# A change to a kernel

A Trainium2 kernel in raw Bass. Each change is traced through the code before it is run; then its result is given, and at the end why.

## The inputs

From the reference program:

~~~python
D_MODEL = 1024
BATCH = 1
SEQ = 256
DEPTH = 2
N_MIXERS = 2
N_A = (DEPTH + 1) // 2
N_B = DEPTH // 2
EPS = 1e-6
A_HEADS = 4
A_DQK = D_MODEL // 8
A_DV = D_MODEL // 4
A_CHUNK = 64
A_TOK = 2 * A_HEADS * A_DQK + 2 * A_HEADS * A_DV + 2 * A_HEADS
B_HEADS = 16
B_KV_HEADS = 2
B_GROUP = B_HEADS // B_KV_HEADS
B_HD = D_MODEL // 16
B_WINDOW = 128
B_BLOCK = 128
B_TOK = (B_HEADS + 2 * B_KV_HEADS) * B_HD
ROT_DIM = B_HD // 4
ROPE_THETA = 500000.0
N_MEM = 256
M_HEADS = 4
M_HD = D_MODEL // 8
M_Q = M_HEADS * M_HD
A_IN = A_TOK + M_Q
B_IN = B_TOK + M_Q
A_OUT = A_HEADS * A_DV + M_Q
B_OUT = B_HEADS * B_HD + M_Q
D_FF = 256 * ((8 * D_MODEL // 3 + 255) // 256)
DEPTH_2 = 1
CHUNK = 64
SSD_EXPAND = 2
SSD_INNER = SSD_EXPAND * D_MODEL
SSD_HEAD_DIM = 64
SSD_HEADS = SSD_INNER // SSD_HEAD_DIM
SSD_GROUPS = 4
SSD_HPG = SSD_HEADS // SSD_GROUPS
SSD_STATE = 128
SSD_CONV = 4
SSD_XBC = SSD_INNER + 2 * SSD_GROUPS * SSD_STATE
SCONV_DIM = D_MODEL
SCONV_K = 3
def setup_inputs(seed=0):
    out = dict(first_inputs(seed))
    for name, value in second_inputs(seed + 1).items():
        if name != "x":
            out[name + "_2"] = value
    return out
def setup_inputs(seed=0):
    import zlib
    import numpy as np
    out = dict(_drawn_inputs(seed))
    spreads = {}
    factors = {'mem_norm_g': 8.0,
     'ffn2_norm_g': 2.892,
     'xa_q_norm_g': 8.0,
     'xa_k_norm_g': 8.0,
     'a_h_norm_g': 3.782,
     'b_q_norm_g': 8.0,
     'b_k_norm_g': 8.0,
     'b_sinks': 200.0,
     'ssd_conv_b_2': 30.692,
     'norm_mix_w_2': 3.495,
     'd_skip_2': 57.0,
     'ssd_norm_w_2': 41.845,
     'norm_ffn_w_2': 5.353}
    for name, (base, spread) in spreads.items():
        noise = np.random.default_rng([zlib.crc32(name.encode()), seed]).standard_normal(out[name].shape)
        drawn = base * np.exp(spread * noise) if base else spread * noise
        out[name] = __import__('jax').numpy.asarray(drawn.astype(out[name].dtype))
    for name, factor in factors.items():
        out[name] = (out[name] * factor).astype(out[name].dtype)
    return out
~~~

## The kernel

This version passes the check below. Parts that the changes do not touch are left out, as marked.

~~~python
from contextlib import ExitStack
import concourse.bass as bass
import numpy as np
from concourse import mybir
F32 = mybir.dt.float32
F32R = mybir.dt.float32r
I32 = mybir.dt.int32
ALU = mybir.AluOpType
ACT = mybir.ActivationFunctionType
AXX = mybir.AxisListType.X
P = 128
T = 256
D = 1024
# ... lines 14 to 16 left out
RING = 3
UNIT = 2048
EPS = 1e-6
# ... lines 20 to 25 left out
SETS = {"lnexp": "natural_log_exp_and_others", "silu": "silu_and_others", "exp": "exp_and_others"}
# ... lines 27 to 34 left out
    def at(self, step):
        return self.known[step] if self.known else 1
def plan_units():
    first, opens = {}, []
    def add(name, pattern):
        first[name] = len(opens)
        opens.extend(c == "g" for c in pattern)
# ... lines 42 to 64 left out
def build(nc, a, out, known=None):
    U, OPENS = plan_units()
    NU = len(OPENS)
    fills = [sum(OPENS[v] for v in range(u + 1) if v % RING == u % RING) for u in range(NU)]
    counts = {e: Count((known or {}).get(e)) for e in ("vec", "act", "pe", "pool", "root")}
    vec, act_, pe_, pool_, root_ = (counts[e] for e in ("vec", "act", "pe", "pool", "root"))
    with ExitStack() as ctx:
        def sb(name, shape, dt=F32):
            return ctx.enter_context(nc.sbuf_tensor(name, shape, dt))
        def sem(name):
            return ctx.enter_context(nc.semaphore(name))
        w_raw = sb("w_raw", [P, RING, UNIT])
        w_hi = sb("w_hi", [P, RING, UNIT], F32R)
        w_lo = sb("w_lo", [P, RING, UNIT], F32R)
# ... lines 79 to 81 left out
        y_hi = sb("y_hi", [P, 16, T], F32R)
        y_lo = sb("y_lo", [P, 16, T], F32R)
        rstd = sb("rstd", [P, T])
        r2 = sb("r2", [P, T])
        norms = sb("norms", [P, 12])
        ssq, rn_v, rn_y, rn_t, rcol = norms[:, 0:4], norms[:, 4:6], norms[:, 6:8], norms[:, 8:10], norms[:, 10:12]
        ident = sb("ident", [P, P])
        ones = sb("ones", [P, P])
        cols = sb("cols", [P, 3, P])
# ... lines 91 to 103 left out
        small = sb("small", [P, 64])
# ... lines 105 to 107 left out
        ps = ctx.enter_context(nc.psum_tensor("ps", [P, 8, 512], F32))
        STAT = 7
# ... lines 110 to 113 left out
        rows = tiles(KB(44, 1.5), P)
        pos = KB(39, 1).bitcast(I32)
        sq_out = tiles(KB(0, 8), D)
        gate_s, h_s = tiles(KB(8, 2)), tiles(KB(10, 2))
        memin = tiles(KB(24, 8), D)
        fin_gain, x_gain, yout = KB(12, 4), tiles(KB(16, 8), D), tiles(KB(24, 8), D)
        w_landed = [sem(f"w_landed{s}") for s in range(RING)]
        w_rounded = sem("w_rounded")
        w_split = sem("w_split")
        w_used = sem("w_used")
# ... lines 124 to 130 stand in the diff
        fin_loaded = sem("fin_loaded")
        x_new = sem("x_new")
        xh_ready, xl_ready = sem("xh_ready"), sem("xl_ready")
        squared, stat_done = sem("squared"), sem("stat_done")
        rs_vec, rs_act = sem("rs_vec"), sem("rs_act")
        ffn_gu, ffn_silu, ffn_h, ffn_ht, ffn_hh, ffn_hl = (sem(n) for n in ("ffn_gu", "ffn_silu", "ffn_h", "ffn_ht", "ffn_hh", "ffn_hl"))
        vec_done, act_done, pe_done, pool_done = (sem(n) for n in ("vec_done", "act_done", "pe_done", "pool_done"))
        def g_src(w, c):
            v = w.rearrange("(k p) c -> p k c", p=P)[:, :, bass.ds(c, 256)]
            return v[:, 0:4], v[:, 4:8]
# ... lines 141 to 143 left out
        FFNS = [(a["ffn1_w_in"][0], a["ffn1_w_in"][0], FF, a["ffn1_w_out"][0]), (a["ffn2_w_in"][0], a["ffn2_w_in"][0], FF, a["ffn2_w_out"][0]),
                (a["ffn1_w_in"][1], a["ffn1_w_in"][1], FF, a["ffn1_w_out"][1]), (a["ffn2_w_in"][1], a["ffn2_w_in"][1], FF, a["ffn2_w_out"][1]),
                (a["w_gate_2"][0], a["w_up_2"][0], 0, a["w_down_2"][0])]
        def gu_src(f, half, i):
            gate, up, at, _ = FFNS[f]
# ... lines 149 to 153 left out
        vec_rows = []
# ... lines 155 to 172 left out
        vector("b_q", a["b_q_norm_g"], 1)
        vector("b_k", a["b_k_norm_g"], 1)
        vector(tuple(f"sconv_w{k}" for k in range(3)), m128(a["sconv_w_2"][0]), 24)
# ... lines 176 to 182 stand in the diff
        PHASES = [("mem", "mem", None), ("ffn0", "ffn0", None), ("mixa", "mix0", 0.5), ("ffn1", "ffn1", 1.0),
                  ("ffn2", "ffn2", 0.5), ("mixb", "mix1", 0.5), ("ffn3", "ffn3", 1.0), ("ssd", "ssd", 0.5),
                  ("ffn4", "ffn4", 0.5),
                  ("final", "final", 1.0)]
        MIXES = [p[0] for p in PHASES if not p[0].startswith("ffn")]
# ... lines 188 to 193 stand in the diff
            return ps[:, 2 * half + tt, :]
        def turn_bank(n, k):
            name = PHASES[n][0]
            if n == 1:
                return k // 2
            if name.startswith("ffn"):
                return 6 + k // 2 % 2
            return (4 + (U[{"ssd": "dt"}.get(name, name)] + 2) % RING, STAT)[k // 2 % 2]
        def block_of(n, k):
            return ps[:, turn_bank(n, k), (k % 2) * T:(k % 2) * T + T]
        def normed_of(n):
            return (xg_hi, xg_lo) if n else (y_hi, y_lo)
        nth = {int(p[0][3:]): k for k, p in enumerate(q for q in PHASES if q[0].startswith("ffn"))}
# ... lines 207 to 274 left out
        def bank(u):
            return 4 + u % RING
        def wide(ap, n=2):
            return ap.unsqueeze(1).broadcast_to([ap.shape[0], n, ap.shape[1]])
# ... lines 279 to 288 stand in the diff
                    sp.wait_ge(w_split, u - RING + 1 + 6 * i)
                raw = w_raw[:, u % RING, :]
                for j, part in enumerate(src):
                    if split_cols:
# ... lines 293 to 299 stand in the diff
                    for half in range(2):
                        load(v + half, gu_src(f, half, i), n, split_cols=True)
                gate_up(u, 0)
                for i in (1, 2):
                    gate_up(u + 3 * i - 1, i)
                    load(u + 3 * i + 1, down_src(f, i - 1))
                if f == 4:
                    sp.dma_start(fin_gain, a["final_norm_w_2"].partition_broadcast(P)).then_inc(fin_loaded, 16)
                with sp.Fori(0, (NI - 3) // 2) as n:
                    for j in range(2):
                        i, v = 3 + j, u + 8 + 3 * j
                        gate_up(v, 2 * n + i, n)
# ... lines 312 to 318 stand in the diff
                for j in range(2):
                    sp.dma_start(gate_bias[:, j:j + 1], a["a_gate_b"][0][4 * j:4 * j + 4].unsqueeze(1)).then_inc(loaded, 16)
                for dst, src in ((dt_bias, a["dt_bias_2"]), (a_log, a["a_log_2"])):
                    sp.dma_start(dst, src[0].unsqueeze(1)).then_inc(loaded, 16)
                for dst, src in ((sinks[:, :], a["b_sinks"]), (d_all, a["d_skip_2"]), (pos, a["positions"])):
                    sp.dma_start(dst, src[0].partition_broadcast(P)).then_inc(loaded, 16)
# ... lines 325 to 331 stand in the diff
            def mixa():
                for j, c in enumerate([A_GATES] + [256 * k for k in range(12)][:4] + [D + 256 * k for k in range(4)]
                                      + [A_TOK, A_TOK + 256] + [2 * D + 256 * k for k in range(4)]):
                    load(U["mixa"] + j, g_src(a["a_w_in"][0], c))
                for j in range(6):
                    load(U["mixa_out"] + j, d_src(a["a_w_out"][0], 256 * j))
# ... lines 338 to 342 left out
            def ssd():
# ... lines 344 to 364 left out
                for j in range(4):
                    load(U["sproj"] + j, g_src(a["w_sconv_proj_2"][0], 256 * j))
                for j in range(4):
                    load(U["w_o"] + j, d_src(a["w_o_2"][0], 256 * j))
            for name, _, _ in PHASES:
                if name.startswith("ffn"):
# ... lines 371 to 384 stand in the diff
            pool.memset(rows[:, :, :], 0.0).then_inc(pool_done, pool_("rows 0"))
            pool.memset(ones[:, :], 1.0).then_inc(pool_done, pool_("ones"))
            pool.memset(ident[:, :], 0.0).then_inc(pool_done, pool_("ident 0"))
            pool.wait_ge(pool_done, pool_.at("ident 0"))
            pool.affine_select(out=ident[:, :], in_=ident[:, :], compare_op=ALU.not_equal, fill=1.0, base=0,
                               pattern=[[-1, P]], channel_multiplier=1).then_inc(pool_done, pool_("ident"))
            def fill(dst, name, steps):
                pool.memset(dst, 0.0).then_inc(pool_done, pool_(name + " 0"))
                for j, (view, value, base, pattern, compare) in enumerate(steps):
                    pool.wait_ge(pool_done, pool_.at(f"{name} {j}"))
# ... lines 395 to 431 left out
            def ssd():
                def squares(i):
                    pool.wait_ge(act_done, act_.at(f"S zsq {i}"))
                    if i < 4:
                        pool.wait_ge(pool_done, pool_.at(f"S s {(7, 15, 15, 23)[i]}"))
# ... lines 437 to 439 left out
                    pool.tensor_tensor(s_zsq[:, i % 4], z[:, 0], z[:, 1], ALU.add).then_inc(pool_done, pool_(f"S zsq {i}"))
# ... lines 441 to 443 left out
                    for i in {14: (0,), 15: (1,), 18: (2, 3), 21: (4, 5), 22: (6, 7)}.get(c, ()):
                        squares(i)
# ... lines 446 to 461 stand in the diff
                for k in range(4 * half_, 4 * half_ + 4):
                    act.wait_ge(turned, 2 * n + half_ + 1)
# ... lines 464 to 470 stand in the diff
                    act.wait_ge(x_new, 4 * (n - 2) + tt + 3)
                act.activation(sq_out[:, tt], (x if n else memin)[:, tt], ACT.Square, accum_out=ssq[:, tt:tt + 1]).then_inc(squared, 1)
            def norm(n, gain, u):
                round_(u + 1)
                high(n, gain, 0)
                round_(u + 2)
# ... lines 477 to 486 stand in the diff
                act.activation(y, y, ACT.Exp, scale=-0.5).then_inc(rs_act, 1)
            def ffn(f, n, gain):
                u = U[f"ffn{f}"]
                if f:
                    norm(n, gain, u)
# ... lines 492 to 537 left out
                    step(u + 8 + 6 * (bodies - 1), NI - 2, 1)
                    step(u + 11 + 6 * (bodies - 1), NI - 1, 0)
            def mem(n, gain):
# ... lines 541 to 559 stand in the diff
                for j in range(2):
                    evacuated(u + j)
                    q = xq[:, 2 * j:2 * j + 2]
                    act.activation(xsq[:, 2 * j:2 * j + 2], q, ACT.Square).then_inc(act_done, act_(f"{tag} xsq {j}"))
                    act.activation(q, q, ACT.Identity, scale=gain_qk[:, layer:layer + 1]).then_inc(act_done, act_(f"{tag} xq {j}"))
            def mem_exps(tag, p):
                act.wait_ge(vec_done, vec.at(f"{tag} m -max"))
                for h in range(4):
                    for tt in range(2):
                        c = 2 * h + tt
                        act.activation(p[:, c], ps[:, h, tt * T:tt * T + T], ACT.Exp, scale=m_r[:, c:c + 1], bias=m_stat[:, c:c + 1],
                                       accum_out=m_sum[:, c:c + 1]).then_inc(act_done, act_(f"{tag} m exp {c}"))
# ... lines 572 to 580 left out
            def mixa(n, gain):
# ... lines 582 to 625 left out
                def tanh(j):
                    evacuated(u + 11 + j)
                    act.activation(a_o[:, 2 * j:2 * j + 2], a_o[:, 2 * j:2 * j + 2], ACT.Tanh,
                                   scale=0.5).then_inc(act_done, act_(f"A tanh {j}"))
                def high(j):
                    act.wait_ge(vec_done, vec.at(f"A y {j}"))
                    act.activation(y_hi[:, 2 * j:2 * j + 2], a_h[:, 2 * j:2 * j + 2], ACT.Copy).then_inc(act_done, act_(f"A hi {j}"))
# ... lines 633 to 648 left out
            def mixb(n, gain):
# ... lines 650 to 681 left out
                def exps(b):
                    act.wait_ge(vec_done, vec.at(f"B sink {b}"))
                    for h in range(4 * b, 4 * b + 4):
                        for blk, (lo, hi) in enumerate(BLOCKS):
                            s = b_s[:, h % 8, lo:hi]
                            act.activation(s, s, ACT.Exp, scale=b_r[:, blk, h:h + 1], bias=b_stat[:, 1, h, blk:blk + 1],
                                           accum_out=b_stat[:, 2, h, blk:blk + 1]).then_inc(act_done, act_(f"B exp {h} {blk}"))
# ... lines 689 to 713 left out
            def ssd(n, gain):
# ... lines 715 to 729 left out
                def tap(c, at):
                    q = 2 * (c % 2)
                    evacuated(U["bc"] + at)
                    for t in range(2):
                        act.activation(s_cv[:, q + t], s_in[:, q + t], ACT.Identity, scale=col("conv_w3", conv_tile(c) + t),
                                       bias=col("conv_b", conv_tile(c) + t)).then_inc(act_done, act_(f"S tap {c} {t}"))
# ... lines 736 to 744 left out
                def exps(j):
                    use("exp")
                    for h in range(4 * j, 4 * j + 4):
                        if h % 2 == 0:
                            act.wait_ge(vec_done, vec.at(f"S seg {h}"))
                            for i in (h, h + 1):
                                act.activation(s_e[:, i % 6, P:2 * P], half(i % 4 // 2, i)[:, P:], ACT.Exp,
                                               bias=bias_col[:, 64 + i:65 + i]).then_inc(act_done, act_(f"S e {i} 1"))
# ... lines 753 to 794 left out
                for j in range(4):
# ... lines 796 to 802 left out
                    for t in range(2):
                        act.activation(tiles(sc_v[:, q])[:, t], tiles(sc_prod[:, q])[:, t], ACT.Identity,
                                       scale=col("sconv_w2", 2 * j + t)).then_inc(act_done, act_(f"S stap {j} {t}"))
                conv_high(3)
                for j in range(4):
                    round_(U["sproj"] + j + 2)
                    act.wait_ge(vec_done, vec.at(f"S merged {j}"))
                    act.activation(xg_hi[:, 2 * j:2 * j + 2], s_merged[:, 2 * j:2 * j + 2], ACT.Copy).then_inc(act_done, act_(f"S mhi {j}"))
                for j in range(3):
                    round_(U["w_o"] + j + 2)
            def branch_gate(g, name, j):
                evacuated(U[name] + j)
                act.activation(g, g, ACT.Tanh, scale=0.5).then_inc(act_done, act_(f"S {name} {j}"))
            def z_square(i):
                act.wait_ge(vec_done, vec.at(f"S yz {i}"))
                act.activation(s_z[i], s_x[:, 2 * i:2 * i + 2], ACT.Square).then_inc(act_done, act_(f"S zsq {i}"))
            def high_tiles(ks):
# ... lines 820 to 826 stand in the diff
                    ffn(int(name[3:]), n, gain)
# ... lines 828 to 842 stand in the diff
            def split(u, i=0):
                if isinstance(i, int) and u + 6 * i >= NU:
                    return
                s = u % RING
# ... lines 847 to 852 stand in the diff
                    dve.wait_ge(xh_ready, 8 * n + (k | 1) + 1)
                    dve.scalar_tensor_tensor(out=xl[:, k], in0=block_of(n, k), scalar=col(gain, k),
                                             in1=xh[:, k].bitcast(F32), op0=ALU.mult,
                                             op1=ALU.subtract).then_inc(xl_ready, 1)
            def add(n, factor, u, j):
                tt, h = quarters(n)[j]
                xc = x[:, tt, 512 * h:512 * h + 512]
                if j < 3:
                    dve.wait_ge(acc_ready, 3 * (n - 2) + j + 1)
                else:
                    dve.wait_ge(w_used, u)
                dve.scalar_tensor_tensor(out=xc, in0=quarter(tt, h), scalar=factor, in1=xc,
                                         op0=ALU.mult, op1=ALU.add).then_inc(x_new, 1)
            def norm(n, gain, factor, u):
# ... lines 867 to 873 left out
            def root(*args, **kw):
                for _ in root_steps(*args, **kw):
                    pass
            def root_steps(result, stat, v, y, t, scale, eps=EPS, name=None):
# ... lines 878 to 886 left out
                dve.wait_ge(rs_vec, 4 * k + 2)
                dve.scalar_tensor_tensor(out=t, in0=t, scalar=-0.5, in1=v, op0=ALU.mult,
                                         op1=ALU.mult).then_inc(rs_vec, 1)
                yield
                dve.wait_ge(rs_vec, 4 * k + 3)
                dve.scalar_tensor_tensor(out=result, in0=t, scalar=1.5, in1=y, op0=ALU.add,
                                         op1=ALU.mult).then_inc(rs_vec, 1)
                dve.wait_ge(rs_vec, 4 * k + 4)
            def token_root(n):
                dve.wait_ge(squared, 2 * n + 2)
# ... lines 897 to 902 stand in the diff
            def evac(dst, u, i=0, scale=1.0, r=None):
                dve.wait_ge(w_used, u + 1 + 6 * i)
                dve.scalar_tensor_tensor(out=dst, in0=tiles(ps[:, bank(u), :]), scalar=scale, in1=wide(rstd[:, :] if r is None else r),
                                         op0=ALU.mult, op1=ALU.mult).then_inc(drained[u % RING], 1)
            def ffn(f, n, gain, factor):
# ... lines 908 to 951 left out
                if peel:
                    step(u + 8 + 6 * (bodies - 1), NI - 2, 1)
# ... lines 954 to 977 stand in the diff
                r = KB(48, 4)
                dve.wait_ge(vec_done, vec.at("M ksum"))
# ... lines 980 to 990 left out
            def rope_angles():
# ... lines 992 to 997 left out
                for j, shift in ((1, 0.0), (0, 0.25)):
# ... lines 999 to 1008 left out
                    src = ang
                    for k, c in enumerate((c1, c2, c3)):
# ... lines 1011 to 1013 left out
                        src = rope[:, j]
# ... lines 1015 to 1039 left out
            def mixa(n, gain, factor):
# ... lines 1041 to 1061 left out
                one = ones[0:4, 0:1].broadcast_to([4, T])
# ... lines 1063 to 1155 left out
                        dve.tensor_tensor(b_s[:, h % 8], ps[:, BANK["S", h], 0:384], window[:, :], ALU.add).then_inc(vec_done, vec(f"B s {h}"))
# ... lines 1157 to 1437 left out
            dve.memset(pair_rows[:, :], 0.0).then_inc(vec_done, vec("pair_rows 0"))
            dve.wait_ge(vec_done, vec.at("pair_rows 0"))
# ... lines 1440 to 1446 stand in the diff
                    ffn(int(name[3:]), n, gain, factor)
                elif name != "final":
# ... lines 1449 to 1475 stand in the diff
            def block_passes(dst, wsl, w_at, xh, xl, start, stop, inc=None):
                s = wsl
                hi, lo = w_hi[:, s, w_at:w_at + P], w_lo[:, s, w_at:w_at + P]
                pe.matmul(dst, hi, xh, start=start, stop=False, skip_group_check=True)
# ... lines 1480 to 1502 stand in the diff
                    if ready and n == 0:
                        ready(k)
                    last = block_passes(ps[:, b, n * T:n * T + T], s, k * 256 + off, xh[:, kt0 + k],
                                        xl[:, kt0 + k], opens and n == 0 and k == 0, k == 7)
                last.then_inc(w_used, 1)
            def gate_up(u, half_, it=0, norm=None, first=None):
                s = u % RING
                pe.wait_ge(w_split, u + 1 + 6 * it)
                for tt in range(2):
                    if first is not None:
                        pe.wait_ge(ffn_h, first + tt)
                    for k in range(4):
# ... lines 1515 to 1517 left out
                        tok = slice(tt * P, tt * P + P)
# ... lines 1519 to 1521 left out
                    if norm is not None and norm > 1 and half_ == 0 and tt == 0:
                        turn(norm, 2)
                        turn(norm, 3)
                last.then_inc(w_used, 1)
            def d_unit(u, it=0, Y=None, y0=0, start=False, norm=None, hidden=None):
                s = u % RING
                yh, yl = Y or (y_hi, y_lo)
# ... lines 1529 to 1534 stand in the diff
                    if norm is not None and j < 3:
                        last.then_inc(acc_ready, 1)
                    if norm is not None and norm < len(PHASES) - 1 and j in (1, 2):
                        turn(norm, j - 1)
                    if hidden and j == 1:
                        hidden()
                last.then_inc(w_used, 1)
            def turn(n, j):
                tt, h = QUARTERS[j]
                if n > 1:
                    pe.wait_ge(x_new, 4 * (n - 2) + j + 1)
                for k in range(4 * h, 4 * h + 4):
                    last = pe.transpose(block_of(n, k)[:, tt * P:tt * P + P], (x if n else memin)[:, tt, k * P:k * P + P], ident[:, :])
                if tt:
                    last.then_inc(turned, 1)
            def token_row(n):
                pe.wait_ge(rs_vec, root_.at(f"norm {n}") + 3)
                for tt in range(2):
                    last = pe.matmul(ps[:, STAT, tt * P:tt * P + P], rcol[:, tt:tt + 1].broadcast_to([P, P]), ident[:, :], start=True, stop=True)
                last.then_inc(stat_done, 1)
            def ffn(f, n):
# ... lines 1556 to 1583 left out
                        gate_up(u + 8 + 3 * j, 0, b)
                        gate_up(u + 9 + 3 * j, 1, b)
                        down(u + 10 + 3 * j, 2 * b + 2 + j, j, b, hidden=lambda: hidden(2 * b + 3 + j))
# ... lines 1587 to 1604 stand in the diff
                    last = pe.matmul(ps[:, h // 2, (h % 2) * T:(h % 2) * T + T], ones[:, :], tiles(KB(40, 4))[:, h],
                                     start=True, stop=True)
                last.then_inc(pe_done, pe_("M ksum"))
                g_unit(u + 3, X=(y_hi, y_lo))
# ... lines 1609 to 1832 left out
            def ssd(n):
# ... lines 1834 to 1898 left out
                for j in range(4):
                    k = U["aproj"] + 2 * j
                    pe.wait_ge(vec_done, vec.at("S lo 7"))
                    g_unit(k, X=(y_hi, y_lo))
                    pe.wait_ge(vec_done, vec.at("S lo 15"))
                    g_unit(k + 1, X=(y_hi, y_lo), kt0=8, into=k, opens=False)
                for j in range(12):
                    g_unit(U["sconv"] + j)
                for j in range(4):
                    g_unit(U["sproj"] + j, X=(y_hi, y_lo), ready=lambda k: pe.wait_ge(vec_done, vec.at(f"S slo {k // 2}")))
                for j in range(4):
# ... lines 1910 to 1920 stand in the diff
                if name.startswith("ffn"):
                    ffn(int(name[3:]), n)
                elif name != "final":
                    {"mem": mem, "mixa": mixa, "mixb": mixb, "ssd": ssd}[name](n)
# ... lines 1925 to 1930 left out
def kernel(**inputs):
# ... lines 1932 to 1940 left out
    _, marks = program(None)
    nc, _ = program(marks)
    return run_bass_kernel_spmd(nc, [arrays], core_ids=[0]).results[0]["out_0_dram"]
~~~

## The check

Each version is built for the chip and then run in the instruction-level simulator with its race detector on. The run must end, and the outputs must be finite and agree with the reference within bounds. A version can fail by a data race, a semaphore race, a deadlock, NaN or inf, wrong values, a read of memory that it has not written, or a refusal by the build. The simulator fills memory that was never written with NaN and refuses most reads of bytes that still belong to an earlier tile.

## Change 1, to the kernel above

~~~diff
--- before.py
+++ after.py
@@ -124,7 +124,9 @@
         drained = [sem(f"drained{b}") for b in range(RING)]
         loaded = sem("loaded")
         gain_loaded = sem("gain_loaded")
-        x_loaded, mem_loaded = sem("x_loaded"), sem("mem_loaded")
+        x_loaded, mem_loaded = sem("x_loaded"), [sem(f"mem_loaded{h}") for h in range(2)]
+        half_landed = [sem(f"half_landed{u}") for u in range(2)]
+        half_rounded, half_split = sem("half_rounded"), sem("half_split")
         stored = sem("stored")
         acc_ready = sem("acc_ready")
         turned = sem("turned")
@@ -176,7 +178,8 @@
         vector(tuple(f"conv_w{k}" for k in range(4)), m128(a["ssd_conv_w_2"][0]), 96, 1)
         vector("conv_b", r128(a["ssd_conv_b_2"][0]), 24, 1)
         vector("ssd_norm", r128(a["ssd_norm_w_2"][0]), 16, 2)
-        N_SMALL = sum(P // v[1].shape[1] for v in vec_rows[1:]) + 8
+        N_SMALL = sum(P // v[1].shape[1] for v in vec_rows[2:]) + 8
+        N_EARLY = 24
         def col(name, k=0):
             tile, at = GAIN[name]
             return cols[:, tile, at + k:at + k + 1]
@@ -188,6 +191,8 @@
         LAST = ([p[0] for p in PHASES if p[0].startswith("ffn")] or [""])[-1]
         norm_of = {p[0]: (n, p[1], p[2]) for n, p in enumerate(PHASES)}
         QUARTERS = ((0, 0), (1, 0), (0, 1), (1, 1))
+        FINAL = ((0, 0, 512), (0, 512, 512), (1, 0, 512), (1, 512, 256), (1, 768, 256))
+        fin_sum, fin_b, fin_v, fin_y, fin_t = (small[:, 8 * k:8 * k + 8] for k in range(5))
         def quarters(n):
             return QUARTERS if n < len(PHASES) - 1 else ((0, 0), (0, 1), (1, 0), (1, 1))
         def quarter(tt, half):
@@ -279,10 +284,15 @@
         block = ctx.enter_context(nc.Block())
         @block.sync
         def _(sp):
-            sp.dma_start(memin, a["mem"][0].rearrange("(k p) d -> p k d", p=P)).then_inc(mem_loaded, 16)
+            def mem_half(h):
+                sp.dma_start(memin[:, :, 512 * h:512 * h + 512], a["mem"][0].rearrange("(k p) d -> p k d", p=P)[:, :, 512 * h:512 * h + 512]).then_inc(mem_loaded[h], 16)
+            mem_half(0)
             sp.wait_ge(pool_done, pool_.at("rows 0"))
-            sp.dma_start(rows[0:8, 0, :], vec_rows[0][1]).then_inc(gain_loaded, 16)
-            def load(u, src, i=0, split_cols=False):
+            for at, ap, n, _ in vec_rows[0:2]:
+                sp.dma_start(rows[at:at + n, 0, :], ap).then_inc(gain_loaded, 16)
+            def landing(u, j):
+                return half_landed[u] if u < 2 and j == 0 else w_landed[u % RING]
+            def load(u, src, i=0, split_cols=False, between=None):
                 if isinstance(i, int) and u + 6 * i >= NU:
                     return
                 if u >= RING:
@@ -293,7 +303,9 @@
                         dst = raw.rearrange("p (k c) -> p k c", k=4)[:, :, 256 * j:256 * j + 256]
                     else:
                         dst = raw[:, 1024 * j:1024 * j + 1024].rearrange("p (k c) -> p k c", k=part.shape[1])
-                    sp.dma_start(dst, part).then_inc(w_landed[u % RING], 16)
+                    sp.dma_start(dst, part).then_inc(landing(u, j), 16)
+                    if j == 0 and between:
+                        between()
             def ffn(f):
                 u = U[f"ffn{f}"]
                 def gate_up(v, i, n=0):
@@ -312,7 +324,7 @@
                         load(v + 2, down_src(f, 2 * n + i - 1), n)
                 load(u + 3 * NI - 1, down_src(f, NI - 1))
             def small_inputs():
-                for at, ap, n, tile in vec_rows[1:]:
+                for at, ap, n, tile in vec_rows[2:]:
                     w = ap.shape[1]
                     for c in range(0, P, w):
                         sp.dma_start(rows[at:at + n, tile, c:c + w], ap).then_inc(loaded, 16)
@@ -325,7 +337,7 @@
                 sp.dma_start(inv_freq[:, :], a["inv_freq"]).then_inc(loaded, 16)
             def mem():
                 for j in range(3):
-                    load(U["mem"] + j, g_src(a["mem_w_kv"], 256 * j))
+                    load(U["mem"] + j, g_src(a["mem_w_kv"], 256 * j), between=None if j else lambda: mem_half(1))
                 sp.dma_start(x[:, :, :], a["x"][0].rearrange("(k p) d -> p k d", p=P)).then_inc(x_loaded, 16)
                 small_inputs()
                 load(U["mem"] + 3, g_src(a["mem_w_kv"], 768))
@@ -371,14 +383,15 @@
                     ffn(int(name[3:]))
                 elif name != "final":
                     {"mem": mem, "mixa": mixa, "mixb": mixb, "ssd": ssd}[name]()
-            for tt in range(2):
-                for h in range(2):
-                    if h:
-                        sp.wait_ge(vec_done, vec.at(f"out {tt}"))
-                    else:
-                        sp.wait_ge(act_done, act_.at(f"out {tt}"))
-                    f = slice(512 * h, 512 * h + 512)
-                    sp.dma_start(out[0][tt * P:tt * P + P, f], yout[:, tt, f]).then_inc(stored, 16)
+            def store(tt, h):
+                f = slice(512 * h, 512 * h + 512)
+                sp.dma_start(out[0][tt * P:tt * P + P, f], yout[:, tt, f]).then_inc(stored, 16)
+            sp.wait_ge(vec_done, vec.at("out 0 1"))
+            store(0, 1)
+            sp.wait_ge(pool_done, pool_.at("out 0 0"))
+            store(0, 0)
+            sp.wait_ge(vec_done, vec.at("out 1 1"))
+            store(1, 1)
             sp.wait_ge(stored, 64)
         @block.gpsimd
         def _(pool):
@@ -446,16 +459,28 @@
             for name, _, _ in PHASES[:-1]:
                 if name in ("mixa", "mixb", "ssd"):
                     {"mixa": mixa, "mixb": mixb, "ssd": ssd}[name]()
+            n = norm_of["final"][0]
+            for tt in range(2):
+                pool.wait_ge(vec_done, vec.at("F gain"))
+                pool.wait_ge(x_new, 4 * (n - 2) + 2 * tt + 1)
+                pool.tensor_tensor(x_gain[:, tt, 0:512], x[:, tt, 0:512], fin_gain[:, 0:512], ALU.mult).then_inc(pool_done, pool_(f"x gain {tt}"))
+            pool.wait_ge(vec_done, vec.at("F r 0"))
+            pool.wait_ge(pool_done, pool_.at("x gain 0"))
+            pool.tensor_tensor(yout[:, 0, 0:512], x_gain[:, 0, 0:512], rcol[:, 0:1].broadcast_to([P, 512]), ALU.mult).then_inc(pool_done, pool_("out 0 0"))
         @block.scalar
         def _(act):
             roots = [0]
             def round_(u, i=0):
                 if isinstance(i, int) and u + 6 * i >= NU:
                     return
-                act.wait_ge(w_landed[u % RING], 32 * (u // RING + 1) + 64 * i)
+                act.wait_ge(w_landed[u % RING], 32 * (u // RING + 1) - (16 if u % RING < 2 else 0) + 64 * i)
                 if u >= RING:
                     act.wait_ge(w_used, u - RING + 1 + 6 * i)
                 act.activation(w_hi[:, u % RING, :], w_raw[:, u % RING, :], ACT.Copy).then_inc(w_rounded, 1)
+            def round_half(u, j):
+                act.wait_ge(w_landed[u] if j else half_landed[u], 16)
+                c = slice(1024 * j, 1024 * j + 1024)
+                act.activation(w_hi[:, u, c], w_raw[:, u, c], ACT.Copy).then_inc(w_rounded if j else half_rounded, 1)
             def evacuated(u, i=0):
                 act.wait_ge(drained[u % RING], fills[u] + 2 * i)
             def high(n, gain, half_):
@@ -464,7 +489,8 @@
                     act.activation(normed_of(n)[0][:, k], block_of(n, k), ACT.Identity, scale=col(gain, k)).then_inc(xh_ready, 1)
             def square(n, tt):
                 if n == 0:
-                    act.wait_ge(mem_loaded, 16)
+                    for h in range(2):
+                        act.wait_ge(mem_loaded[h], 16)
                 elif n == 1:
                     act.wait_ge(x_loaded, 16)
                 else:
@@ -477,10 +503,11 @@
                 square(n, 0)
                 high(n, gain, 1)
                 square(n, 1)
-            def root(y, v):
+            def root(y, v, load=True):
                 k = roots[0]
                 roots[0] += 1
-                act.preload_act_table_set(SETS["lnexp"])
+                if load:
+                    act.preload_act_table_set(SETS["lnexp"])
                 act.wait_ge(rs_vec, 4 * k + 1)
                 act.activation(y, v, ACT.Ln).then_inc(rs_act, 1)
                 act.wait_ge(rs_act, 2 * k + 1)
@@ -541,19 +568,21 @@
                 u = U["mem"]
                 act.wait_ge(vec_done, vec.at("mem gain"))
                 high(n, gain, 0)
-                round_(u + 1)
+                round_half(u, 1)
                 high(n, gain, 1)
+                for j in range(2):
+                    round_half(u + 1, j)
                 for tt in range(2):
                     square(n, tt)
+                root(rn_y, rn_v, load=False)
                 round_(u + 2)
-                root(rn_y, rn_v)
-                round_(u + 3)
-                for half_ in range(2):
-                    high(n + 1, PHASES[1][1], half_)
                 for j in range(2):
                     evacuated(u + j)
                     act.activation(tiles(KB(40 + 2 * j, 2)), mem_k[:, 2 * j:2 * j + 2],
                                    ACT.Square).then_inc(act_done, act_(f"M sq {j}"))
+                round_(u + 3)
+                for half_ in range(2):
+                    high(n + 1, PHASES[1][1], half_)
                 round_(u + 4)
                 round_(u + 5)
             def query_squares(tag, u, xq, xsq, layer):
@@ -820,7 +849,8 @@
                 for k in ks:
                     act.wait_ge(vec_done, vec.at(f"S yn {k}"))
                     act.activation(y_hi[:, k], s_x[:, k], ACT.Copy).then_inc(act_done, act_(f"S hi {k}"))
-            round_(0)
+            act.preload_act_table_set(SETS["lnexp"])
+            round_half(0, 0)
             for name, gain, _ in PHASES:
                 n = norm_of[name][0]
                 if name.startswith("ffn"):
@@ -828,15 +858,28 @@
                 elif name != "final":
                     {"mem": mem, "mixa": mixa, "mixb": mixb, "ssd": ssd}[name](n, gain)
             n = norm_of["final"][0]
-            for tt in range(2):
-                for h in range(2):
-                    j = 2 * tt + h
-                    act.wait_ge(x_new, 4 * (n - 2) + j + 1)
-                    act.activation(sq_out[:, tt, 512 * h:512 * h + 512], x[:, tt, 512 * h:512 * h + 512], ACT.Square, accum_out=ssq[:, j:j + 1]).then_inc(squared, 1)
-                root(rn_y[:, tt:tt + 1], rn_v[:, tt:tt + 1])
-                act.wait_ge(rs_vec, 4 * roots[0])
-                act.wait_ge(vec_done, vec.at(f"x gain {tt}"))
-                act.activation(yout[:, tt, 0:512], x_gain[:, tt, 0:512], ACT.Identity, scale=rcol[:, tt:tt + 1]).then_inc(act_done, act_(f"out {tt}"))
+            act.preload_act_table_set(SETS["lnexp"])
+            def sum_square(k):
+                tt, c, w = FINAL[k]
+                act.wait_ge(x_new, 4 * (n - 2) + k + 1)
+                act.activation(sq_out[:, tt, c:c + w], x[:, tt, c:c + w], ACT.Square, accum_out=fin_sum[:, k:k + 1]).then_inc(act_done, act_(f"F sq {k}"))
+            def seed(tt, k):
+                act.wait_ge(vec_done, vec.at(f"F b {tt}"))
+                act.wait_ge(act_done, act_.at(f"F sq {k}"))
+                act.activation(fin_y[:, tt:tt + 1], fin_sum[:, k:k + 1], ACT.Ln, scale=1.0 / D, bias=fin_b[:, tt:tt + 1]).then_inc(act_done, act_(f"F ln {tt}"))
+                act.wait_ge(act_done, act_.at(f"F ln {tt}"))
+                act.activation(fin_y[:, tt:tt + 1], fin_y[:, tt:tt + 1], ACT.Exp, scale=-0.5).then_inc(act_done, act_(f"F y {tt}"))
+            sum_square(0)
+            sum_square(1)
+            seed(0, 1)
+            for k in (2, 3, 4):
+                sum_square(k)
+            seed(1, 4)
+            act.wait_ge(vec_done, vec.at("F r 1"))
+            act.wait_ge(pool_done, pool_.at("x gain 1"))
+            act.activation(yout[:, 1, 0:512], x_gain[:, 1, 0:512], ACT.Identity, scale=rcol[:, 1:2]).then_inc(act_done, act_("out 1 0"))
+            act.wait_ge(act_done, act_.at("out 1 0"))
+            act.dma_start(out[0][P:, 0:512], yout[:, 1, 0:512]).then_inc(stored, 16)
         @block.vector
         def _(dve):
             roots = [0]
@@ -847,6 +890,11 @@
                 dve.wait_ge(w_rounded, u + 1 + 6 * i)
                 dve.tensor_tensor(w_lo[:, s, :], w_raw[:, s, :], w_hi[:, s, :].bitcast(F32),
                                   ALU.subtract).then_inc(w_split, 1)
+            def split_half(u, j):
+                dve.wait_ge(w_rounded if j else half_rounded, u + 1)
+                c = slice(1024 * j, 1024 * j + 1024)
+                dve.tensor_tensor(w_lo[:, u, c], w_raw[:, u, c], w_hi[:, u, c].bitcast(F32),
+                                  ALU.subtract).then_inc(w_split if j else half_split, 1)
             def low(n, gain, half_):
                 xh, xl = normed_of(n)
                 for k in range(4 * half_, 4 * half_ + 4):
@@ -897,6 +945,8 @@
                 root(rcol, ssq[:, 0:2], rn_v, rn_y, rn_t, 1.0 / D, name=f"norm {n}")
             def token_row(n):
                 token_root(n)
+                row_copy(n)
+            def row_copy(n):
                 dve.wait_ge(stat_done, MIXES.index(PHASES[n][0]) + 1)
                 dve.tensor_copy(rstd[:, :], ps[:, STAT, 0:T]).then_inc(vec_done, vec(f"rstd {n}"))
                 dve.wait_ge(vec_done, vec.at(f"rstd {n}"))
@@ -954,24 +1004,27 @@
                     step(u + 11 + 6 * (bodies - 1), NI - 1, 0)
             def mem(n, gain, factor):
                 u = U["mem"]
-                split(u)
+                split_half(u, 0)
                 low(n, gain, 0)
-                split(u + 1)
+                split_half(u, 1)
                 low(n, gain, 1)
+                for j in range(2):
+                    split_half(u + 1, j)
+                token_root(n)
                 split(u + 2)
-                dve.wait_ge(pe_done, pe_.at("vectors"))
-                dve.tensor_copy(cols[:, 0, 8:], ps[:, 3, 8:P]).then_inc(vec_done, vec("cols 0"))
-                dve.tensor_copy(cols[:, 1:, :], ps[:, 3, P:3 * P].rearrange("p (a b) -> p a b", a=2)).then_inc(vec_done, vec("cols"))
-                token_row(n)
+                row_copy(n)
                 evac(mem_k[:, 0:2], u)
                 evac(mem_k[:, 2:4], u + 1)
                 split(u + 3)
                 for half_ in range(2):
                     low(n + 1, PHASES[1][1], half_)
                 evac(tiles(KB(32, 2)), u + 2)
-                split(u + 4)
+                dve.wait_ge(pe_done, pe_.at("vectors"))
+                dve.tensor_copy(cols[:, 0, N_EARLY:], ps[:, STAT, N_EARLY:P]).then_inc(vec_done, vec("cols 0"))
+                dve.tensor_copy(cols[:, 1:, :], ps[:, STAT, P:3 * P].rearrange("p (a b) -> p a b", a=2)).then_inc(vec_done, vec("cols"))
                 dve.wait_ge(pe_done, pe_.at("M ksum"))
                 dve.tensor_copy(KB(44, 4), ps[:, 0:2, :].rearrange("p a b -> p (a b)")).then_inc(vec_done, vec("M ksum"))
+                split(u + 4)
                 evac(tiles(KB(34, 2)), u + 3)
                 split(u + 5)
             def mem_keys():
@@ -1440,7 +1493,7 @@
             for j in range(2):
                 dve.memset(pair_rows[64 * j:64 * j + 64, 16 + j:17 + j], 1.0).then_inc(vec_done, vec(f"pair_rows {j + 1}"))
             dve.wait_ge(pe_done, pe_.at("mem gain"))
-            dve.tensor_copy(cols[:, 0, 0:8], ps[:, STAT, 0:8]).then_inc(vec_done, vec("mem gain"))
+            dve.tensor_copy(cols[:, 0, 0:N_EARLY], ps[:, STAT, 0:N_EARLY]).then_inc(vec_done, vec("mem gain"))
             for name, gain, factor in PHASES:
                 n = norm_of[name][0]
                 if name.startswith("ffn"):
@@ -1449,27 +1502,52 @@
                     {"mem": mem, "mixa": mixa, "mixb": mixb, "ssd": ssd}[name](n, gain, factor)
             n, gain, factor = norm_of["final"]
             dve.wait_ge(fin_loaded, 16)
-            def final_root(tt):
-                c = slice(tt, tt + 1)
-                dve.wait_ge(squared, 2 * n + 2 * tt + 2)
-                dve.tensor_tensor(ssq[:, c], ssq[:, 2 * tt:2 * tt + 1], ssq[:, 2 * tt + 1:2 * tt + 2], ALU.add).then_inc(vec_done, vec(f"ssq {tt}"))
-                dve.wait_ge(vec_done, vec.at(f"ssq {tt}"))
-                root(rcol[:, c], ssq[:, c], rn_v[:, c], rn_y[:, c], rn_t[:, c], 1.0 / D)
-            def gained(tt):
-                dve.wait_ge(x_new, 4 * (n - 2) + 2 * tt + 1)
-                dve.tensor_tensor(x_gain[:, tt, 0:512], x[:, tt, 0:512], fin_gain[:, 0:512], ALU.mult).then_inc(vec_done, vec(f"x gain {tt}"))
+            dve.tensor_scalar(fin_gain, fin_gain, -0.5, None, ALU.mult).then_inc(vec_done, vec("F gain"))
+            def final_add(k):
+                tt, c, w = FINAL[k]
+                if k < 4:
+                    dve.wait_ge(acc_ready, 3 * (n - 2) + k + 1)
+                else:
+                    dve.wait_ge(w_used, NU)
+                xc = x[:, tt, c:c + w]
+                dve.scalar_tensor_tensor(out=xc, in0=quarter(tt, c // 512)[:, c % 512:c % 512 + w], scalar=factor, in1=xc,
+                                         op0=ALU.mult, op1=ALU.add).then_inc(x_new, 1)
+            def one(ap, tt):
+                return ap[:, tt:tt + 1]
+            def refine(tt):
+                dve.wait_ge(act_done, act_.at(f"F y {tt}"))
+                dve.wait_ge(vec_done, vec.at(f"F v {tt}"))
+                dve.tensor_scalar(one(fin_t, tt), one(fin_y, tt), one(fin_y, tt), one(fin_v, tt), ALU.mult, ALU.mult).then_inc(vec_done, vec(f"F t {tt}"))
+                dve.wait_ge(vec_done, vec.at(f"F t {tt}"))
+                dve.scalar_tensor_tensor(out=one(rcol, tt), in0=one(fin_t, tt), scalar=-3.0, in1=one(fin_y, tt), op0=ALU.add,
+                                         op1=ALU.mult).then_inc(vec_done, vec(f"F r {tt}"))
+                dve.wait_ge(vec_done, vec.at(f"F r {tt}"))
+            def last_sum(tt, k):
+                dve.wait_ge(act_done, act_.at(f"F sq {k}"))
+                dve.wait_ge(vec_done, vec.at(f"F b {tt}"))
+                dve.scalar_tensor_tensor(out=one(fin_v, tt), in0=one(fin_sum, k), scalar=1.0 / D, in1=one(fin_b, tt), op0=ALU.mult,
+                                         op1=ALU.add).then_inc(vec_done, vec(f"F v {tt}"))
             def output(tt):
                 dve.scalar_tensor_tensor(out=yout[:, tt, 512:], in0=x[:, tt, 512:], scalar=rcol[:, tt:tt + 1], in1=fin_gain[:, 512:],
-                                         op0=ALU.mult, op1=ALU.mult).then_inc(vec_done, vec(f"out {tt}"))
-            add(n, factor, NU, 0)
-            add(n, factor, NU, 1)
-            gained(0)
-            final_root(0)
-            add(n, factor, NU, 2)
-            add(n, factor, NU, 3)
-            gained(1)
+                                         op0=ALU.mult, op1=ALU.mult).then_inc(vec_done, vec(f"out {tt} 1"))
+            final_add(0)
+            final_add(1)
+            dve.wait_ge(act_done, act_.at("F sq 0"))
+            dve.tensor_scalar(one(fin_b, 0), one(fin_sum, 0), 1.0 / D, EPS, ALU.mult, ALU.add).then_inc(vec_done, vec("F b 0"))
+            last_sum(0, 1)
+            final_add(2)
+            refine(0)
+            final_add(3)
+            final_add(4)
+            dve.wait_ge(act_done, act_.at("F sq 2"))
+            dve.tensor_scalar(one(fin_t, 2), one(fin_sum, 2), 1.0 / D, EPS, ALU.mult, ALU.add).then_inc(vec_done, vec("F part"))
+            dve.wait_ge(act_done, act_.at("F sq 3"))
+            dve.wait_ge(vec_done, vec.at("F part"))
+            dve.scalar_tensor_tensor(out=one(fin_b, 1), in0=one(fin_sum, 3), scalar=1.0 / D, in1=one(fin_t, 2), op0=ALU.mult,
+                                     op1=ALU.add).then_inc(vec_done, vec("F b 1"))
             output(0)
-            final_root(1)
+            last_sum(1, 4)
+            refine(1)
             output(1)
         @block.tensor
         def _(pe):
@@ -1480,23 +1558,28 @@
                 pe.matmul(dst, hi, xl, start=False, stop=False, skip_group_check=True)
                 last = pe.matmul(dst, lo, xh, start=False, stop=stop, skip_group_check=True)
                 return last
-            def row_passes(dst, xh, xl, s, at, start, stop):
-                hi, lo = w_hi[:, s, at:at + 512], w_lo[:, s, at:at + 512]
+            def row_passes(dst, xh, xl, s, at, start, stop, width=512):
+                hi, lo = w_hi[:, s, at:at + width], w_lo[:, s, at:at + width]
                 pe.matmul(dst, xh, hi, start=start, stop=False, skip_group_check=True)
                 pe.matmul(dst, xh, lo, start=False, stop=False, skip_group_check=True)
                 return pe.matmul(dst, xl, hi, start=False, stop=stop, skip_group_check=True)
-            def g_unit(u, i=0, X=None, kt0=0, offs=(0, P), into=None, norm=None, opens=True, ready=None):
+            def g_unit(u, i=0, X=None, kt0=0, offs=(0, P), into=None, norm=None, opens=True, ready=None, halves=False):
                 s, b = u % RING, 4 + (u if into is None else into) % RING
                 xh, xl = X or (xg_hi, xg_lo)
-                pe.wait_ge(w_split, u + 1 + 6 * i)
+                if halves:
+                    pe.wait_ge(half_split, u + 1)
+                else:
+                    pe.wait_ge(w_split, u + 1 + 6 * i)
                 if opens and fills[u] > 1:
                     pe.wait_ge(drained[s], fills[u] - 1 + 2 * i)
                 order = [(n, off, k) for n, off in enumerate(offs) for k in range(8)]
-                if norm is not None:
+                if norm is not None or halves:
                     order = [(n, off, k) for h in range(2) for n, off in enumerate(offs) for k in range(4 * h, 4 * h + 4)]
                 for n, off, k in order:
+                    if halves and (n, k) == (0, 4):
+                        pe.wait_ge(w_split, u + 1)
                     if norm is not None and n == 0:
-                        if k == 4:
+                        if norm and k == 4:
                             turn(norm, 2)
                             turn(norm, 3)
                         pe.wait_ge(xl_ready, 8 * norm + k + 1)
@@ -1529,6 +1612,14 @@
                 pe.wait_ge(w_split, u + 1 + 6 * it)
                 for j, (tt, h) in enumerate(quarters(norm or 0)):
                     tok = slice(tt * P, tt * P + P)
+                    if j == 3 and norm == len(PHASES) - 1:
+                        for c in (0, 256):
+                            for k in range(2):
+                                last = row_passes(quarter(tt, h)[:, c:c + 256], yh[:, y0 + k, tok], yl[:, y0 + k, tok], s, k * D + 512 * h + c,
+                                                  start and k == 0, k == 1, width=256)
+                            if c == 0:
+                                last.then_inc(acc_ready, 1)
+                        continue
                     for k in range(2):
                         last = row_passes(quarter(tt, h), yh[:, y0 + k, tok], yl[:, y0 + k, tok], s, k * D + 512 * h,
                                           start and k == 0, k == 1)
@@ -1587,18 +1678,18 @@
                 down(u + 3 * NI - 1, NI - 1, 0, norm=n + 1)
             def mem(n):
                 u = U["mem"]
-                g_unit(u, X=(y_hi, y_lo), norm=n)
-                pe.wait_ge(loaded, 16 * N_SMALL)
-                for tile in range(3):
-                    last = pe.transpose(ps[:, 3, tile * P:tile * P + P], rows[:, tile, :], ident[:, :])
-                last.then_inc(pe_done, pe_("vectors"))
-                g_unit(u + 1, X=(y_hi, y_lo))
+                g_unit(u, X=(y_hi, y_lo), norm=n, halves=True)
+                g_unit(u + 1, X=(y_hi, y_lo), halves=True)
                 token_row(n)
                 pe.wait_ge(x_loaded, 16)
-                pe.wait_ge(vec_done, vec.at("cols"))
                 for j in range(4):
                     turn(n + 1, j)
                 g_unit(u + 2, X=(y_hi, y_lo))
+                pe.wait_ge(loaded, 16 * N_SMALL)
+                pe.wait_ge(vec_done, vec.at(f"rstd {n}"))
+                for tile in range(3):
+                    last = pe.transpose(ps[:, STAT, tile * P:tile * P + P], rows[:, tile, :], ident[:, :])
+                last.then_inc(pe_done, pe_("vectors"))
                 pe.wait_ge(xl_ready, 8 * n + 16)
                 for h in range(4):
                     pe.wait_ge(act_done, act_.at(f"M sq {h // 2}"))
@@ -1910,11 +2001,12 @@
                     pe.wait_ge(vec_done, vec.at(f"S mlo {j}"))
                     d_unit(U["w_o"] + j, Y=(xg_hi, xg_lo), y0=2 * j, start=j == 0, norm=n + 1 if j == 3 else None)
             pe.wait_ge(pool_done, pool_.at("ident"))
-            pe.wait_ge(gain_loaded, 16)
-            pe.transpose(ps[:, STAT, 0:8], rows[0:8, 0, :], ident[0:8, 0:8]).then_inc(pe_done, pe_("mem gain"))
-            pe.wait_ge(mem_loaded, 16)
+            pe.wait_ge(gain_loaded, 32)
+            pe.transpose(ps[:, STAT, 0:N_EARLY], rows[0:N_EARLY, 0, :], ident[0:N_EARLY, 0:N_EARLY]).then_inc(pe_done, pe_("mem gain"))
             pe.wait_ge(vec_done, vec.at("mem gain"))
-            for j in range(2):
+            for j in range(4):
+                if j % 2 == 0:
+                    pe.wait_ge(mem_loaded[j // 2], 16)
                 turn(0, j)
             for name, _, _ in PHASES:
                 n = norm_of[name][0]
~~~

### Trace

1. Hunks in order.
 - Semaphores: `mem_loaded` becomes two; `half_landed[2]`, `half_rounded`, `half_split` are new.
 - Small vectors: `vec_rows[0:2]` go early; `N_SMALL` counts from row 2; `N_EARLY = 24`.
 - `FINAL` has five pieces; `fin_*` are views of `small`.
 - SP: memory input in two column halves, `landing`, `between`, new stores.
 - Pool: `x gain` products and `out 0 0`.
 - ACT: `round_` threshold, `round_half`, two-part `square(0)`, `root(load=)`, reordered `mem`, new final.
 - DVE: `split_half`, `row_copy`, reordered `mem`, "vectors" copied from bank 7 instead of 3, new final.
 - PE: `row_passes(width)`, `g_unit(halves)`, `if norm and k == 4`, split last quarter in `d_unit`, reordered `mem`, and start-up now runs `turn(0, j)` for four j.

2. Weight landing counts. Units 0 and 1 send part 0 to `half_landed[u]` and part 1 to `w_landed[u]`. So `w_landed[0]` is 16 after unit 0 and 48 after unit 3. `round_(3)` waits for 32*2 - 16 = 48. Unit 4 needs 48 on slot 1, and unit 5 needs 64 on slot 2, which has no missing part. A loop trip adds 64 as before. The counts agree.

3. Half splits. Can DVE read a half before ACT rounds it? `split_half(0, 0)` waits `half_rounded` >= 1, `split_half(0, 1)` waits `w_rounded` >= 1, and the pair for unit 1 waits for 2 on each. ACT issues `round_half(0,0)`, (0,1), (1,0), (1,1), one increment each. PE waits `half_split` >= u + 1, then at (n, k) = (0, 4) `w_split` >= u + 1. With the `halves` order, the k 0..3 passes of both column groups use w columns k*256+off below 1024, which is half 0. This closes.

4. Memory input. `mem_half(0)` fills columns 0..511 and `mem_half(1)` 512..1023. `turn(0, 0)` and `turn(0, 1)` have h = 0, so k is 0..3 and columns 0..511; they follow `mem_loaded[0]`. `turn(0, 2)` and `turn(0, 3)` read columns 512..1023 after `mem_loaded[1]`. ACT's `square(0, tt)` waits for both. The SBUF side is ordered.

5. PSUM side of the same turns: where do the eight blocks of phase 0 go? `block_of(n, k)` is `ps[:, turn_bank(n, k), (k % 2) * T : ...]`. For n = 0 the name is "mem", so neither `n == 1` nor the ffn branch applies, and the result is `(4 + (U["mem"] + 2) % RING, STAT)[k // 2 % 2]`. The start-up rounds unit 0, and `mem` follows with unit u's second half, so U["mem"] is 0 and the pair is (6, 7).
 - k = 0, 1: bank 6, columns 0..255 and 256..511.
 - k = 2, 3: bank 7, the same two column ranges.
 - k = 4, 5: bank 6, the same ranges again.
 - k = 6, 7: bank 7 again.
 Blocks 4..7 therefore reuse exactly the bytes of blocks 0..3.

6. Who reads blocks 0..3, and what holds the second writes back? ACT `high(0, gain, 0)` waits `turned` >= 1, then reads `block_of(0, k)` for k 0..3. DVE `low(0, gain, 0)` reads the same blocks in `scalar_tensor_tensor(... in0=block_of(n, k) ...)` and increments `xl_ready` after each. In the old code start-up ran only j = 0, 1. The other two turns stood in `g_unit` at k == 4, after PE had waited `xl_ready` >= 4 at k = 3, so all readers of blocks 0..3 were finished. The diff changes the condition to `if norm and k == 4`; with norm = 0 it is false, and that order disappears.

7. Is there a replacement wait? The new start-up is: wait `pool_done`, `gain_loaded` >= 32, transpose, wait "mem gain"; then j = 0 waits `mem_loaded[0]`, j = 1 turns and raises `turned` to 1, j = 2 waits `mem_loaded[1]` >= 16, and `turn(0, 2)` writes. Inside `turn`, only `if n > 1: pe.wait_ge(x_new, ...)` waits, and n is 0. `mem_loaded[1]` is incremented by a DMA that SP issues after the first part of unit 0. SP waits nothing from ACT's `high` or DVE's `low` before issuing it. So no chain runs from the readers of blocks 0..3 to this write.

8. Following it: once `turned` is 1, ACT waits also for "mem gain", given before the turns, and starts reading bank 6. PE can start `turn(0, 2)` into bank 6, columns 0..127 and 256..383, as soon as the second half of the memory lands. DVE's `low` is later still, because `split_half(0, 0)` stands before it and each pair waits `xh_ready`. PE's write and the ACT and DVE reads touch the same partitions and bytes. The Trainium skill's PSUM page says engines in one bank and quadrant at one time collide, and that nothing in hardware arbitrates. Even if the DMA is late enough, nothing records the order. On a fast landing, `xh` or `xl` for k 0..3 would mix in blocks 4..7.

9. Phase 1's turns: does `for j in range(4): turn(n + 1, j)` share this? For n = 1 `turn_bank` is k // 2, banks 0..3, with eight distinct blocks. It does not.

10. STAT moves. "mem gain" is copied out of bank 7 before the turns, since PE waits for it. `token_row(0)` writes bank 7 after `g_unit(u)`, which waited `xl_ready` up to 8. The three "vectors" transposes wait "rstd 0", so the row copy has been made. DVE copies after "vectors". This closes. Whether the `vec_rows[1]` rows end at 24 lies in lines left out.

11. Progress in `mem`. ACT reaches `square` without needing PE beyond `turned`; DVE's `token_root(0)` needs `squared` >= 2; PE's `token_row` needs that root; `evac` needs `w_used` 1 and 2. `split(2)` follows `round_(2)`, which follows the root. No cycle appears.

12. Final phase. `acc_ready` gets j = 0, 1, 2 and one more for the first half of the last quarter, matching `final_add(3)`; `final_add(4)` waits `w_used` >= NU. The scaling is -0.5*g*(t - 3)*y = g*y*(1.5 - 0.5*v*y*y), the right Newton step. `stored` gets three SP stores and one ACT store, 64. This closes.

13. Weighing: one fault remains, and it is unordered on every schedule: PE's `turn(0, 2)` and `turn(0, 3)` overwrite banks 6 and 7 with no wait for the ACT and DVE reads of blocks 0..3. It occurs in the first phase, ahead of any output comparison, so the race detector is expected to report it before wrong values can be judged.

Verdict before the run: it fails with a data race (chance of passing: 4 in 100).

### Result

The version failed with a data race.

~~~text
PsumBankConflict: PSUM bank conflict (core 0): PE WRITE(ps) and the earlier Activation READ(ps) both use PSUM bank 6, partitions 0-31, and nothing orders them: the earlier instruction is Activation instruction #3 and engine PE is only synchronized with Activation instructions through #0.
Prior Instruction I-1235 : ACT Activation wait:S[turned]>=1 out=[dt.float32r@y_hi_set+256:[[4096, 128], [1, 256]]] in=[dt.float32@ps_set+3328:[[4096, 128], [1, 256]], 0, dt.float32@cols_set+1:[[384, 128], [1, 1]], 0] func=ActivationFunctionType.Identity  update:S[xh_ready]++1
Current Instruction I-5090 :  PE Matmult wait:S[mem_loaded1]>=16 out=[dt.float32@ps_set+3072:[[4096, 128], [1, 128]]] in=[dt.float32@ident_set:[[128, 128], [1, 128]], dt.float32@scr_set+6656:[[14336, 128], [1, 128]]] start_tensor_calc=True stop_tensor_calc=True is_transpose=True tile_size=(128, 128) tile_position=(0, 0) 
~~~

## Trying a fix

Steps 5 to 8 found this fault. Instruction I-5090 is `turn(0, 2)`, waiting only on `mem_loaded1`, and it writes bank 6, still read by I-1235, the ACT `high` behind `turned` >= 1. A repair needs eight separate blocks. The final phase shares the slip: `final_add(3)` reads bank 3 during PE's second piece.

~~~diff
--- before.py
+++ after.py
@@ -200,5 +200,5 @@
         def turn_bank(n, k):
             name = PHASES[n][0]
-            if n == 1:
+            if n < 2:
                 return k // 2
             if name.startswith("ffn"):
@@ -1506,5 +1506,5 @@
             def final_add(k):
                 tt, c, w = FINAL[k]
-                if k < 4:
+                if k < 3:
                     dve.wait_ge(acc_ready, 3 * (n - 2) + k + 1)
                 else:
~~~

Phase 0 now uses banks 0 to 3, so `turn(0, 2)` and `turn(0, 3)` touch banks 2 and 3 only. Phase 1 reuses the four banks after `g_unit(0)` has waited `xl_ready` >= 8, which follows both readers. `final_add(3)` waits `w_used` >= NU, so bank 3 is quiet; the spare `acc_ready` increment harms no later wait. Left-out lines, such as the early gain rows and the users of `cols`, may still hide a fault, but passing is more likely. Chance of passing: 77 in 100.

The patched version passed the check.

The pass confirms that separate banks remove the reported conflict; the patched version was not run on a chip. The patch cures both unordered pairs and keeps the four early turns. It gives up the overlap of `final_add(3)` with PE's last piece. The try's sentence "A repair needs eight separate blocks" is too strong. What this patch relies on is that the late turns use other banks than the ones being read, and a wait would also do. Another place to mend the first fault is the old `if k == 4` order in `g_unit`, with start-up back at `range(2)`; that would take back the early turns. No run tested either hunk alone, so the second is not proven.

## Why change 1 failed

The deciding rule, in the message and in the Trainium skill's PSUM page, is that accesses of two engines to one bank and quadrant must be ordered. In the old kernel both late turns stood in `g_unit`, behind `xl_ready` >= 4, so every reader of k 0..3 had finished. Change 1 moved them to start-up, behind `mem_loaded[1]` alone, while their blocks still lay in banks 6 and 7. Apart from the collision, a write to the same block can destroy data that is still unread; neither was run on a chip.

The trace in hindsight. The verdict was right, and steps 5 to 7 decided it.

Step 12 is false where it says "This closes". After the first part of the last quarter PE increments `acc_ready`, then writes columns 256..511 of `quarter(1, 1)`, bank 3, while `final_add(3)` may have DVE read columns 0..255 of that bank. Nothing orders the pair. The patched version makes `final_add(3)` wait for `w_used` >= `NU`, which comes after both parts. The failing run stopped earlier, so no run showed that conflict. Step 13's "one fault remains" is false for the same reason: this second unordered pair was there too.

Step 10's doubt about the rows ending at 24 rested on left-out lines; the pass, with `N_EARLY` kept, speaks for it.

To carry over. When transposes or matmul parts are issued earlier or split, compute the PSUM bank of every block and find the wait from each earlier reader; disjoint columns of one bank still need order between engines where the accesses share a quadrant.
